# A change to a kernel

A Trainium2 kernel in raw Bass. Each change is traced through the code before it is run; then its result is given, and at the end why.

## The inputs

From the reference program:

~~~python
D_MODEL = 1024
BATCH = 1
SEQ = 1024
DEPTH = 1
DEC_BATCH = 8
DEC_SEQ = 1
PAST_LEN = 1024
PAGE_SIZE = 128
MIX_WIDTH = D_MODEL
HEAD_DIM = 64
CONV_A_WIDTH = MIX_WIDTH // 4
CONV_A_KERNEL = 31
H_DELTA = (3 * MIX_WIDTH) // (8 * HEAD_DIM)
H_FOX = (3 * MIX_WIDTH) // (8 * HEAD_DIM)
DELTA_WIDTH = H_DELTA * HEAD_DIM
FOX_WIDTH = H_FOX * HEAD_DIM
SHORT_CONV = 4
DELTA_CHUNK = 64
Q_BLOCK = 128
FORGET_BIAS_INIT = 2.0
D_FF = ((-(-8 * D_MODEL // 3) + 255) // 256) * 256
SPLITS = [
    CONV_A_WIDTH,
    2 * CONV_A_WIDTH,
    2 * CONV_A_WIDTH + 3 * DELTA_WIDTH,
    2 * CONV_A_WIDTH + 4 * DELTA_WIDTH,
    2 * CONV_A_WIDTH + 4 * DELTA_WIDTH + H_DELTA,
    2 * CONV_A_WIDTH + 4 * DELTA_WIDTH + 2 * H_DELTA,
    2 * CONV_A_WIDTH + 4 * DELTA_WIDTH + 2 * H_DELTA + 3 * FOX_WIDTH,
]
N_IN = SPLITS[-1] + H_FOX
kernel_name = 'hymba_conformer_gdn_fox_step'
~~~

The reference program's inputs, by name, type and shape:

~~~text
x_prompt: float32 [1, 1024, 1024]
x_sample: float32 [8, 1, 1024]
cache_k: float32 [1, 80, 128, 6, 64]
cache_v: float32 [1, 80, 128, 6, 64]
cache_logf: float32 [1, 80, 128, 6]
page_table: int32 [8, 8]
state_conv_a: float32 [1, 8, 30, 256]
state_conv_b: float32 [1, 8, 3, 1152]
state_delta: float32 [1, 8, 6, 64, 64]
w_in: float32 [1, 1024, 3218]
conv_a_w: float32 [1, 31, 256]
conv_a_b: float32 [1, 256]
ln_a_g: float32 [1, 256]
ln_a_b: float32 [1, 256]
conv_b_w: float32 [1, 4, 1152]
a_log: float32 [1, 6]
dt_bias: float32 [1, 6]
norm_b_g: float32 [1, 64]
f_bias: float32 [1, 6]
w_out: float32 [1, 1024, 1024]
g_pre_mix: float32 [1, 1024]
g_post_mix: float32 [1, 1024]
g_pre_ffn: float32 [1, 1024]
g_post_ffn: float32 [1, 1024]
w_gate: float32 [1, 1024, 2816]
w_up: float32 [1, 1024, 2816]
w_down: float32 [1, 2816, 1024]
~~~

## The kernel

This version passes the check below. Parts that the changes do not touch are left out, as marked.

~~~python
from contextlib import ExitStack
import concourse.bass as bass
import numpy as np
from concourse import mybir
F32 = mybir.dt.float32
F32R = mybir.dt.float32r
I32 = mybir.dt.int32
ALU = mybir.AluOpType
ACT = mybir.ActivationFunctionType
AX_X = mybir.AxisListType.X
P = 128
D = 1024
SEQ = 1024
NS = 8
T = SEQ + NS
KD = D // P
NG = 3
# ... lines 18 to 20 left out
HD = 64
H = 6
PAIRS = H // 2
DW = H * HD
# ... lines 25 to 29 left out
NC = SEQ // P
# ... lines 31 to 37 left out
NV = DW + 3 * H
FIRST_TILES = COL_BETA // P
QC_TILES = 2 * DW // P
NPROJ = FIRST_TILES + QC_TILES
T_A, T_GATE, T_QB, T_KB, T_VB, T_Z, T_QC, T_KC = 0, 2, 4, 7, 10, 13, 16, 19
# ... lines 43 to 52 left out
O_VTOK = O_CONST + 16640
O_PROJ = O_VTOK + 9 * NV * 4 + 24
O_H = O_PROJ + NPROJ * T * 4
O_W = O_H + 2 * KD * T * 4
O_END = 229344
COLS = KD * T * 4
O_FOX = O_END - 3 * NS * NPAGE * H * 4 - 1024
KV_BYTES = NPAGE * DW * 4
O_TAIL_KV = O_FOX - KV_BYTES
# ... lines 62 to 72 left out
def semaphores(nc, ctx, *names):
    got = [nc.alloc_semaphore(n) for n in names]
    ctx.own.extend(got)
    return got
def constants(nc, m):
    off = O_CONST
    def put(name, shape, dt=F32):
        nonlocal off
        t = nc.alloc_sbuf_tensor_at(name, shape, dt, offset=off)
        n = 4
        for s in shape[1:]:
            n *= s
        off += (n + 31) // 32 * 32
        return t
# ... lines 87 to 93 left out
    m.levels = put("levels", [P, 6, HD])
    m.eye64 = put("eye64", [P, HD])
    m.keep64 = put("keep64", [P, HD])
# ... lines 97 to 105 left out
    m.gates = put("gates", [P, NC + 1, 3 * H])
    m.pages = put("pages", [1, NS * NPAGE], I32)
    m.gb = put("gb", [P, 2, NC, 2, PAIRS])
    m.cums = put("cums", [P, NC, 2 * PAIRS])
    m.exps = put("exps", [P, 3, NC, 2 * PAIRS])
    m.beta_exp = put("beta_exp", [P, NC, 2 * PAIRS])
    m.first_rows = put("first_rows", [P, 2, 2 * PAIRS, HD])
    assert off <= O_VTOK, off
def fox_sample_tensors(nc, m):
    at = nc.alloc_sbuf_tensor_at
# ... lines 116 to 122 left out
    assert off + 192 + PAIRS * NS * 2 * 4 <= O_END
    m.fs_den = at("fs_den", [P, NS * H], F32, offset=off)
    m.fs_out = at("fs_out", [P, PAIRS, NS, 2], F32, offset=off + 192)
    m.fs_p_wide = at("fs_p_wide", [P, NS * NPAGE * H + 32 - H], F32, offset=O_FOX + 2 * NS * NPAGE * H * 4)
# ... lines 127 to 132 stand in the diff
    mid = O_PROJ + 2 * COLS
    m.o_first = (1, 2, 3, 0, 4, 5, 6, 7)
    in_first = 6
    lo_at = [far + KD * D * 4 + k * 4096 if k < in_first else mid + 16384 + (k - in_first) * 4096 for k in range(KD)]
    assert lo_at[in_first - 1] + 4096 <= O_END and lo_at[KD - 1] + 4096 <= O_H
    assert lo_at[3] + 4096 <= O_FOX
# ... lines 139 to 150 left out
def load_rows(eng, m, c, to, signal):
    for e in range(2):
        src = m.rows_dram[e, :, c].unsqueeze(0).broadcast_to([HD, 2, 2 * PAIRS * HD])
        eng.dma_start(to[e * HD:(e + 1) * HD].rearrange("p k n t -> p k (n t)"), src).then_inc(signal, 16)
# ... lines 155 to 157 left out
class RowNorm:
    def __init__(self, nc, ctx, tag, off):
        at = nc.alloc_sbuf_tensor_at
        self.sums, self.mean, self.root, self.work = [
            at(f"{tag}_{t}", [P, NC + 1], F32, offset=off + n * 64) for n, t in enumerate(("sums", "mean", "root", "work"))]
        self.squared, self.with_eps, self.rooted, self.inverted, self.chain = semaphores(
            nc, ctx, *[f"{tag}_{n}" for n in ("squared", "with_eps", "rooted", "inverted", "chain")])
        self.steps = 0
    def square(self, act, src, junk, c, n):
        act.activation(junk, src, ACT.Square, accum_out=self.sums[0:n, c:c + 1]).then_inc(self.squared, 1)
    def take_root(self, act, batch, c, n, count=1):
        act.wait_ge(self.with_eps, batch + 1)
        act.activation(self.root[0:n, c:c + count], self.mean[0:n, c:c + count], ACT.Sqrt).then_inc(self.rooted, 1)
# ... lines 171 to 174 left out
    def invert(self, dve, batch, c, n, count=1):
        r, w, mean = [t[0:n, c:c + count] for t in (self.root, self.work, self.mean)]
# ... lines 177 to 212 left out
        at = nc.alloc_sbuf_tensor_at
        self.raw = [at(f"{tag}_raw{s}", [P, KD, P], F32, offset=off + s * 4096) for s in range(2)]
        self.lo = [at(f"{tag}_wlo{s}", [P, KD, P], F32R, offset=off + s * 4096) for s in range(2)]
        self.hi = [at(f"{tag}_whi{s}", [P, KD, P], F32R, offset=off + 8192 + s * 4096) for s in range(2)]
        self.end = off + 16384
def load_norm_rows(nc, m, h_hi, h_lo):
    with Phase(nc) as ctx:
        at = nc.alloc_sbuf_tensor_at
# ... lines 221 to 238 left out
        ps = ctx.enter_context(nc.psum_tensor("ps_rows", [P, 4, 512], F32))
# ... lines 240 to 421 left out
def project_and_convolve(nc, m, h_hi, h_lo, begun):
    with Phase(nc) as ctx:
        at = nc.alloc_sbuf_tensor_at
# ... lines 425 to 433 left out
        R = NC + 1
# ... lines 435 to 481 left out
        k_rows = [at("pc_k_rows", [P, 4, P], F32, offset=ring.end), k_rows_far]
# ... lines 483 to 488 left out
        (w_hi, w_lo, multiplied, act_out, conv_links, b_conv, b_raw, silu_done, squared, u_done, zeroed, a_conv,
         a_samples, b_samples, states_in, sum_rooted, sum_inverted, a_squared, a_eps, a_rooted,
         a_inverted, a_centred, a_scaled, filled, emptied_dve, emptied_act, chain, stored, a_stored, b_stored) = semaphores(
             nc, ctx, *["pc_" + n for n in (
                 "w_hi", "w_lo", "multiplied", "act_out", "conv_links", "b_conv", "b_raw", "silu_done", "squared", "u_done",
                 "zeroed", "a_conv", "a_samples", "b_samples", "states_in",
                 "sum_rooted", "sum_inverted", "a_squared", "a_eps", "a_rooted", "a_inverted", "a_centred", "a_scaled",
                 "filled", "emptied_dve", "emptied_act", "chain", "stored", "a_stored", "b_stored")])
        k_stored = semaphores(nc, ctx, *[f"pc_k_stored{b0}" for b0 in range(2)])
# ... lines 498 to 503 stand in the diff
        w_b = lambda j, tap, n=1: m.cols_b[:, 9 * tap + j:9 * (tap + n - 1) + j + 1:9]
        flat = lambda t: t.rearrange("p b g h -> p (b g h)")
        spread_heads = lambda v: v.unsqueeze(1).broadcast_to([P, R, H])
        raw_gates = m.vtok[:, :, DW:NV]
        slots = {}
        slots[0, 3] = [("own_v",)]
        slots[0, 5], slots[0, 6] = [("state_a",)], [("state_b",)]
        slots[5, 4] = [("a_rows",)]
        slots[8, 5] = [("page_bias",)]
        for j in range(6):
            slots[6 + j, 1] = [("sums", j)]
        slots[11, 6], slots[12, 3], slots[13, 4] = [[("b_rows", g)] for g in range(3)]
        for g in range(NG):
            slots[12, 5 + g] = [("inv", g)]
        for n in range(18):
            slots[(13, 6 + n) if n < 2 else (14 + (n - 2) // 8, (n - 2) % 8)] = [("spread", n // NG, n % NG)]
        slots[16, 0], slots[16, 6], slots[16, 7], slots[17, 7] = [("gates",)], [("cums",)], [("c_sum",)], [("c_rows",)]
        slots[17, 1] = [("own_q",)]
        for g in range(NG):
            slots[18, 1 + g] = [("mean", g)]
        slots[17, 4], slots[17, 6] = [[("k_rows", 0, b0)] for b0 in range(2)]
        slots[18, 5], slots[18, 7] = [[("k_rows", 1, b0)] for b0 in range(2)]
        slots[19, 2] = [("a_sums",)]
# ... lines 527 to 536 stand in the diff
            count = len([i for i in range(n + 1) if on_dve(i) == on_dve(n)])
            eng.wait_ge(emptied_dve if on_dve(n) else emptied_act, count)
        def wait_taken(eng, s):
# ... lines 540 to 543 left out
        with nc.Block() as block:
            @block.sync
            def _(sp):
# ... lines 547 to 556 left out
                wait_emptied(sp, number["c_rows",])
                sp.dma_start(m.c_dram[:], cum_rows[:, 0]).then_inc(m.c_stored, 16)
                for k in range(2):
                    for e in range(2):
                        sp.dma_start(m.rows_dram[e, k].rearrange("c (n t) -> (c n) t", t=HD),
# ... lines 562 to 567 stand in the diff
                sp.wait_ge(a_stored, 16 * 2)
                sp.wait_ge(b_stored, 16 * 2)
                for b0 in range(2):
                    sp.wait_ge(k_stored[b0], 16 * PAIRS)
                sp.wait_ge(k_own_stored, 16)
            @block.gpsimd
            def _(pool):
# ... lines 575 to 582 left out
                pool.dma_start(m.o_f_p[0, 0].rearrange("(c p) h -> p c h", p=P), m.gates[:, 0:NC, 0:H]).then_inc(
                    gates_stored, 16)
                pool.dma_start(m.o_f_s[0, :, 0], m.gates[0:NS, NC, 0:H]).then_inc(gates_stored, 16)
                wait_emptied(pool, number["a_rows",])
                pool.dma_start(m.o_conv_a_p[0, 0], a_rows[0:KA - 1]).then_inc(a_stored, 16)
                pool.dma_start(m.o_conv_a_s[0, :, KA - 2], a_rows[KA - 1:KA - 1 + NS]).then_inc(a_stored, 16)
# ... lines 589 to 594 stand in the diff
                    kind, what = side_work[n][0], side_work[n][1:]
                    bank = side[n % 2]
                    if n >= 2:
# ... lines 598 to 638 left out
                    elif kind == "spread":
                        j, g = what
                        wait_emptied(pe, number["inv", NG - 1])
# ... lines 642 to 669 left out
                    elif kind == "gates":
                        pe.wait_ge(gates_done, 1)
                        for k in range(2):
                            into = bank[:, k * NC * H:(k + 1) * NC * H].rearrange("p (c b i) -> p c b i", b=2, i=PAIRS)
# ... lines 674 to 677 left out
                    elif kind == "cums":
                        wait_emptied(pe, number["gates",])
# ... lines 680 to 682 left out
                    elif kind == "c_sum":
                        logf = m.gates[:, 0:NC, 0:H]
# ... lines 685 to 689 left out
                    elif kind == "c_rows":
                        wait_emptied(pe, number["c_sum",])
                        wait_emptied(pe, number["cums",])
# ... lines 693 to 698 stand in the diff
                            last = pe.transpose(bank[0:NS, j * P:(j + 1) * P], m.proj[:, T_KC + j, SEQ:T], m.ident[:])
                    elif kind == "own_q":
                        wait_taken(pe, QUERIES[2])
                        for j in range(PAIRS):
                            last = pe.transpose(bank[0:NS, j * P:(j + 1) * P], m.proj[:, T_QC + j, SEQ:T], m.ident[:])
                    else:
                        pe.wait_ge(own_done, 1)
# ... lines 706 to 708 left out
                    last.then_inc(filled, 1)
                for s in range(N):
# ... lines 711 to 714 left out
                    for k in range(KD):
# ... lines 716 to 719 left out
                        if k == KD - 1:
                            last.then_inc(multiplied, 1)
# ... lines 722 to 724 left out
            def _(act):
                def cut(s):
                    act.wait_ge(w_in[s % 2], 16 * (s // 2 + 1))
                    if s >= 2:
                        act.wait_ge(multiplied, s - 1)
                    act.copy(ring.hi[s % 2][:], ring.raw[s % 2][:]).then_inc(w_hi, 1)
                def take(s):
                    act.wait_ge(multiplied, s + 1)
# ... lines 733 to 740 left out
                def silu(j):
                    act.wait_ge(b_conv, j + 1)
                    act.activation(m.proj[:, T_QB + j], m.proj[:, T_QB + j], ACT.Silu).then_inc(silu_done, 1)
                    if j < 6:
                        act.wait_ge(silu_done, j + 1)
                        if j >= 2:
                            act.wait_ge(filled, number["sums", j - 2] + 1)
# ... lines 748 to 750 left out
                def empty(*what):
                    n = number[what]
                    act.wait_ge(filled, n + 1)
                    return side[n % 2]
# ... lines 755 to 783 left out
                for s in range(1, N):
# ... lines 785 to 797 left out
                    if s == 19:
                        act.wait_ge(filled, number["spread", 5, NG - 1] + 1)
                        take(s - 1)
                    if s in (20, 21):
                        act.wait_ge(filled, number["a_sums",] + 1)
# ... lines 803 to 805 left out
                    if s == 5:
                        act.wait_ge(gates_done, 1)
                        act.copy(a_rows[:], empty("a_rows")[0:KA - 1 + NS, 0:CA]).then_inc(emptied_act, 1)
                    if s - 1 in CONV:
                        silu(s - 1 - CONV[0])
                    if s == 8:
                        act.copy(flat(m.fs_logf[:]), empty("page_bias")[:, 0:NS * NPAGE * H]).then_inc(emptied_act, 1)
                    if s == 11:
                        wait_emptied(act, number["sums", 5])
# ... lines 815 to 823 left out
                    if s == 13:
                        wait_emptied(act, number["b_rows", 2])
                        act.dma_start(m.o_conv_b_p[0, 0], b_rows[0:KB - 1]).then_inc(b_stored, 16)
                        act.dma_start(m.o_conv_b_s[0, :, KB - 2], b_rows[KB - 1:KB - 1 + NS]).then_inc(b_stored, 16)
                    if s == 16:
                        act.activation(m.exps[:].rearrange("p k c n -> p (k c n)"), empty("cums")[:, 0:3 * NC * H],
                                       ACT.Exp).then_inc(cum_exps, 1)
                        act.mul(neg_c[:], empty("c_sum")[:, 0:NC * H].rearrange("p (t h) -> p h t", h=H), -1.0 / SCALE).then_inc(
                            emptied_act, 1)
                    if s == 17:
                        act.mul(m.fs_q_rows[:], empty("own_q")[0:NS, 0:DW], SCALE).then_inc(emptied_act, 1)
                        out_rows(0, 0)
                        out_rows(0, 1)
                        act.copy(cum_rows[:].rearrange("p k t -> p (k t)"), empty("c_rows")[0:H * NC, 0:3 * P]).then_inc(
                            emptied_act, 1)
                    if s == 18:
                        for j in range(2):
                            act.wait_ge(a_centred, 2 * NG)
                            act.activation(sq_a[:, j], gate[:, j], ACT.Square).then_inc(a_squared, 1)
                        out_rows(1, 0)
                        out_rows(1, 1)
# ... lines 845 to 850 stand in the diff
                        act.copy(own_k_rows[:], empty("own_k")[0:NS, 0:DW]).then_inc(emptied_act, 1)
                        wait_emptied(act, number["own_k",])
                        act.dma_start(m.o_k_s[0, :, 0].rearrange("b h d -> b (h d)"), own_k_rows[:]).then_inc(
                            k_own_stored, 16)
                    if s == 21:
                        act.copy(m.fs_own_all[:], empty("own")[:, 0:NS * H]).then_inc(emptied_act, 1)
                        act.wait_ge(a_scaled, 2 * NG)
# ... lines 858 to 863 stand in the diff
                step = Chain(dve, chain)
                links = [0]
# ... lines 866 to 890 left out
                def conv(s):
# ... lines 892 to 898 left out
                    dve.wait_ge(multiplied, s + 1)
# ... lines 900 to 911 left out
                def empty(*what):
                    n = number[what]
                    dve.wait_ge(filled, n + 1)
                    return side[n % 2]
                def sums(j):
                    to = small[:, 0].rearrange("p (c n) -> p c n", c=CHUNKS)[:, :, 2 * j:2 * j + 2]
                    dve.tensor_scalar(to, empty("sums", j)[:, 0:2 * CHUNKS].rearrange("p (c n) -> p c n", c=CHUNKS), 1e-6,
                                      None, ALU.add).then_inc(emptied_dve, 1)
                def lower_inverse(g):
                    bank, n = empty("inv", g), 512 if g < 2 else NS
                    dve.wait_ge(inv_hi, g + 1)
                    cols = slice(g * 512, g * 512 + n)
# ... lines 924 to 960 left out
                for s in range(1, N):
# ... lines 962 to 987 left out
                    if s == 20:
                        for g in range(NG):
                            bank, n = empty("a_spread", g), 512 if g < 2 else NS
                            cols = slice(g * 512, g * 512 + n)
# ... lines 992 to 1002 left out
                        dve.tensor_copy(m.gb[:].rearrange("p k c b i -> p (k c b i)"), empty("gates")[:, 0:2 * NC * H]).then_inc(
                            emptied_dve, 1)
# ... lines 1005 to 1033 left out
                    elif s in (16, 17):
                        tap_some(4)
                        assert s == 16 or done[0] == 2 * KA, done
                        if s == 16:
                            dve.wait_ge(cum_exps, 1)
                            dve.tensor_copy(m.cums[:].rearrange("p c n -> p (c n)"), empty("cums")[:, 0:NC * H]).then_inc(
                                emptied_dve, 1)
                            wait_emptied(dve, number["gates",])
# ... lines 1042 to 1050 left out
                    if s == 19:
                        dve.tensor_scalar(small_a[:, 0], empty("a_sums")[:, 0:CHUNKS], 1.0 / CA, LN_EPS, ALU.mult,
                                          ALU.add).then_inc(emptied_dve, 1)
# ... lines 1054 to 1070 stand in the diff
                n *= d
            n = (n + 31) // 32 * 32
            space = next(s for s in spaces if s[0] + n <= s[1])
            t = at("dl_" + name, shape, dt, offset=space[0])
# ... lines 1075 to 1087 stand in the diff
        u = put("u", tile)
        neg_w = put("neg_w", tile)
# ... lines 1090 to 1096 stand in the diff
        update, out = 6, 7
        half = lambda e: slice(e * HD, (e + 1) * HD)
        LEVELS = 5
        PIECES = ((0, 3), (3, 6), (6, 8))
        pair_up = [(n, e) for n in range(2 * PAIRS) for e in range(2)]
        names = ("state_zero", "keep_ready", "qd_ready", "diff_added", "gram_done", "rows_done", "uw_done", "ws_done", "s_done",
                 "o_done", "q_spread", "q_exp_done", "decay_done", "u_copied", "w_copied", "o_copied", "q_copied",
                 "beta_decayed", "lt_done", "qk_done", "ke_done", "kd_done", "vb_done", "v_new_done", "s_added", "keys_used",
                 "first_masked", "tt_init", "q_zeroed", "q_high", "q_low")
        (state_zero, keep_ready, qd_ready, diff_added, gram_done, rows_done, uw_done, ws_done, s_done,
         o_done, q_spread, q_exp_done, decay_done, u_copied, w_copied, o_copied, q_copied,
         beta_decayed, lt_done, qk_done, ke_done, kd_done, vb_done, v_new_done, s_added, keys_used,
         first_masked, tt_init, q_zeroed, q_high, q_low) = semaphores(nc, ctx, *["dl_" + n for n in names])
        slot_names = ("x_done", "tt_done", "x_copied", "t_added", "t_turned")
        x_done, tt_done, x_copied, t_added, t_turned = [
            semaphores(nc, ctx, *[f"dl_{n}{s}" for s in range(2)]) for n in slot_names]
        keys_in = semaphores(nc, ctx, *[f"dl_keys_in{p}" for p in range(3)])
        scored = semaphores(nc, ctx, *[f"dl_scored{p}" for p in range(3)])
        tokens = lambda c, n: slice(c * P + n // PAIRS * HD, c * P + n // PAIRS * HD + HD)
# ... lines 1116 to 1122 stand in the diff
            def _(sp):
                def load(b, p):
                    pages = [sp.value_load(m.pages[0:1, b * NPAGE + g:b * NPAGE + g + 1], min_val=0, max_val=NPHYS - 1)
                             for g in range(*PIECES[p])]
                    if b > 0:
                        sp.wait_ge(scored[p], b)
# ... lines 1129 to 1135 stand in the diff
                        if p == 1 and b + 2 < NC:
                            sp.wait_ge(q_exp_done, b + 1)
                            sp.wait_ge(beta_decayed, b + 1)
                            load_rows(sp, m, b + 2, rows[b % 2], m.rows_in[b % 2])
# ... lines 1140 to 1144 left out
            def _(act):
# ... lines 1146 to 1154 left out
                def query_decay(c):
                    act.wait_ge(m.rows_in[c % 2], 32 * (c // 2 + 1))
                    if c >= 4:
                        act.wait_ge(o_done, 2 * (c - 4) + 2)
                    act.activation(qd[c % 4][:], rows[c % 2][:, 0], ACT.Exp).then_inc(q_exp_done, 1)
                def exponents(c):
                    act.wait_ge(diff_added, c + 1)
                    act.activation(decay[:], decay[:], ACT.Exp).then_inc(decay_done, 1)
# ... lines 1163 to 1170 left out
                        act.wait_ge(v_new_done, 2 * c)
                    act.mul(neg_w[:], heads(stage[1]), -1.0).then_inc(w_copied, 1)
                def copy_out(c):
# ... lines 1174 to 1179 stand in the diff
                    if lo is not None:
                        copy_x(lo, 1)
                    if hi is not None:
# ... lines 1183 to 1201 left out
            def _(pool):
                over_t = lambda v: v.unsqueeze(2).broadcast_to(tile)
                over_n = lambda v: v.unsqueeze(1).broadcast_to(tile)
                def keep(c):
                    if c > 0:
                        pool.wait_ge(qk_done, c)
                    pool.tensor_tensor(decay[:], over_n(m.keep64[:]), over_t(m.cums[:, c]), ALU.subtract).then_inc(
                        keep_ready, 1)
                    pool.wait_ge(keep_ready, c + 1)
                    pool.wait_ge(m.rows_in[c % 2], 32 * (c // 2 + 1))
                    pool.tensor_tensor(decay[:], decay[:], rows[c % 2][:, 0], ALU.add).then_inc(diff_added, 1)
                def first_t(c):
                    turned = tt[c % 3][:, 1]
                    pool.wait_ge(lt_done, c + 1)
                    if c >= 3:
                        pool.wait_ge(uw_done, c - 2)
                    pool.tensor_tensor(turned, lt[c % 3][:], over_n(m.levels[:, 0]), ALU.mult).then_inc(first_masked, 1)
                    pool.wait_ge(first_masked, c + 1)
                    pool.tensor_tensor(turned, turned, over_n(m.eye64[:]), ALU.add).then_inc(tt_init, 1)
# ... lines 1221 to 1227 left out
                def scale_decay(c):
                    pool.wait_ge(decay_done, c + 1)
                    if c > 0:
                        pool.wait_ge(lt_done, c)
                    pool.tensor_tensor(beta_decay[:], decay[:], rows[c % 2][:, 1], ALU.mult).then_inc(beta_decayed, 1)
                def decay_queries(c):
                    pool.wait_ge(q_exp_done, c + 1)
                    q = m.proj[:, T_QB:T_QB + PAIRS, c * P:(c + 1) * P].rearrange("p i (b t) -> p b i t", b=2)
# ... lines 1236 to 1243 stand in the diff
                    if lo is not None:
                        multiply_keys(lo, 0)
                    if new is not None:
# ... lines 1247 to 1249 left out
                    if new is not None and new + 1 < NC:
                        keep(new + 1)
# ... lines 1252 to 1254 left out
                        decay_queries(new)
            @block.vector
            def _(dve):
# ... lines 1258 to 1263 stand in the diff
                def turn_first(c):
                    dve.wait_ge(tt_init, c + 1)
                    dve.transpose(flat(c, 0), flat(c, 1)).then_inc(t_turned[c % 2], 1)
                def take_level(c, lv):
                    s = c % 2
                    dve.wait_ge(tt_done[s], of_level(c, lv))
                    dve.wait_ge(t_turned[s], of_turn(c, lv - 1))
                    if lv == LEVELS:
                        dve.copy_predicated(tt[c % 3][:, 1], chosen(lv), heads(2 * s + 1)).then_inc(t_added[s], 1)
                        return
                    dve.copy_predicated(tt[c % 3][:, 0], chosen(lv), heads(2 * s)).then_inc(t_added[s], 1)
                def turn_t(c, lv):
                    dve.wait_ge(t_added[c % 2], of_level(c, lv))
                    dve.transpose(flat(c, 1), flat(c, 0)).then_inc(t_turned[c % 2], 1)
# ... lines 1278 to 1304 left out
                def new_lower(c):
                    dve.wait_ge(gram_done, c + 1)
                    dve.wait_ge(beta_decayed, c + 1)
                    if c >= 3:
                        dve.wait_ge(x_done[(c - 3) % 2], of_level(c - 3, LEVELS))
                    dve.tensor_tensor(of_tile(lt[c % 3][:]), grams[:, :, :, 1], of_tile(beta_decay[:]),
                                      ALU.mult).then_inc(lt_done, 1)
# ... lines 1312 to 1376 left out
            def _(pe):
                def lower_times_t(c, lv):
                    s = c % 2
                    if lv == 1:
                        pe.wait_ge(t_turned[s], of_turn(c, 0))
                    else:
                        pe.wait_ge(t_added[s], of_level(c, lv - 1))
                    for n, e in pair_up:
                        last = pe.matmul(heads(2 * s)[half(e), n], lt[c % 3][half(e), n], tt[c % 3][half(e), 0, n], start=True,
                                         stop=True)
                    last.then_inc(x_done[s], 1)
# ... lines 1388 to 1401 left out
                def spread_query(c):
                    pe.wait_ge(q_low, 1)
                    j, e = divmod(c, 2)
                    pe.matmul(ps[:, 2 * (c % 2) + 1, 0:DW], m.head_hl[:, j, e * HD:e * HD + 1].to_broadcast([P, P]),
                              q_hl[:], start=True, stop=True).then_inc(q_spread, 1)
                def gram(c):
# ... lines 1408 to 1413 left out
                    for n, e in pair_up:
                        i = n % PAIRS
                        into = ps[half(e), stage[n // PAIRS], i * P:(i + 1) * P].rearrange("p (k t) -> p k t", k=2)
# ... lines 1417 to 1442 left out
                def from_state(c, b):
# ... lines 1444 to 1453 left out
                    pe.wait_ge(qd_ready, c + 1)
# ... lines 1455 to 1461 left out
                def from_values(c, b):
# ... lines 1463 to 1468 left out
                    for i in range(PAIRS):
                        for e in range(2):
                            last = pe.matmul(heads(out)[half(e), b * PAIRS + i], v_new[half(e), i],
# ... lines 1472 to 1479 stand in the diff
                        lower_times_t(hi, 4)
                    if done is not None:
# ... lines 1482 to 1509 left out
def attend(nc, m):
    with Phase(nc) as ctx:
        at = nc.alloc_sbuf_tensor_at
# ... lines 1513 to 1519 left out
        def put(name, shape, dt=F32):
            nonlocal off
            t = at("at_" + name, shape, dt, offset=off)
            n = 4
            for d in shape[1:]:
                n *= d
            off += (n + 31) // 32 * 32
            return t
# ... lines 1528 to 1533 left out
        rows = put("rows", [P, DW])
# ... lines 1535 to 1563 left out
        ps = ctx.enter_context(nc.psum_tensor("at_ps", [P, 8, 512], F32))
# ... lines 1565 to 1613 left out
        HL = ("tot", "inv")
# ... lines 1615 to 1619 left out
        for what in opening:
# ... lines 1621 to 1644 left out
        def wait_emptied(eng, what):
            n = place[what]
            eng.wait_ge(emptied_act if by_act[n] else emptied_dve, sum(a == by_act[n] for a in by_act[:n + 1]))
        with nc.Block() as block:
# ... lines 1649 to 1731 left out
            def _(pe):
# ... lines 1733 to 1744 left out
                def fill(n):
# ... lines 1746 to 1772 left out
                    elif kind == "dx":
# ... lines 1774 to 1778 left out
                        for c in range(2):
                            b = 2 * k + c
                            into = bank[:, c * DW // 2:(c + 1) * DW // 2].rearrange("p (i d) -> p i d", i=PAIRS)
# ... lines 1782 to 1876 left out
            def turned(eng, copy, n):
# ... lines 1878 to 1885 left out
            def _(act):
# ... lines 1887 to 1891 left out
                def empty(n):
                    what, bank = items[n], bank_of(n)
                    kind = what[0]
                    if kind == "turn":
                        turned(act, act.copy, n).then_inc(emptied_act, 1)
                        return
                    wait_filled(act, what)
                    if kind == "v":
                        last = act.mul(v_rows[:], bank[0:NS, 0:DW], -1.0)
                    elif kind == "ab":
                        for e in range(2):
                            last = act.copy(ab_all[half(e)], bank[half(e), 0:NS * 2 * H].rearrange(
                                "p (b k i e) -> p e b k i", b=NS, k=2, e=2)[:, e])
                    elif kind == "o":
                        cols = slice(SEQ + NS // 2 * what[1], SEQ + NS // 2 * (what[1] + 1))
                        last = act.copy(m.yT[:, 2:2 + PAIRS, cols], bank[:, 0:PAIRS * NS // 2].rearrange(
                            "p (m b) -> p m b", m=PAIRS))
                    elif kind == "values":
                        s = what[1]
                        if s > 0:
                            wait_filled(act, ("rows", s - 1))
                        last = act.copy(rows[:], bank[:, 0:DW])
                    else:
                        s = what[1]
                        for i in range(PAIRS):
                            taken = bank[:, i * P:(i + 1) * P].rearrange("p (c h) -> p c h", h=32)
                            last = act.copy(m.fs_out[:, i, QUAD * s:QUAD * (s + 1)], taken[:, :, 2 * i:2 * i + 2])
                    last.then_inc(emptied_act, 1)
# ... lines 1920 to 1950 left out
                for u in range(U):
                    mine = [n for n in of_step[u] if by_act[n] or items[n][0] in HL]
# ... lines 1953 to 1968 left out
            def _(dve):
# ... lines 1970 to 1996 left out
                def empty(n):
# ... lines 1998 to 2028 left out
                    elif kind == "sums":
                        i = what[1]
                        if i < PAIRS:
                            into = small[:, 0, 0:NC * H].rearrange("p (c h) -> p c h", h=H)[:, :, 2 * i:2 * i + 2]
                            sums = bank[:, 0:2 * NC].rearrange("p (c e) -> p c e", e=2)
                        else:
                            into, sums = small[:, 0, NC * H:], bank[:, 0:H]
# ... lines 2036 to 2083 left out
                for u in range(U):
                    mine = [n for n in of_step[u] if not by_act[n]]
# ... lines 2086 to 2103 left out
def mix_and_feed(nc, m):
    with Phase(nc) as ctx:
        at = nc.alloc_sbuf_tensor_at
# ... lines 2107 to 2114 left out
        TH = T // 2
        TQ = TH // 2
        KH = KD // 2
        BLOCK = KH * TH * 4
        STAT = KH * P * 4
# ... lines 2120 to 2151 left out
        sums = [at(f"ff_sum{n}", [P, KH, P], F32, offset=mid + n * STAT) for n in range(4)]
# ... lines 2153 to 2157 left out
        kept = far + 4 * BLOCK
# ... lines 2159 to 2187 left out
        ps = ctx.enter_context(nc.psum_tensor("mf_ps", [P, 8, 512], F32))
        bank = lambda b: ps[:, b]
# ... lines 2190 to 2278 left out
        with nc.Block() as block:
            @block.sync
            def _(sp):
# ... lines 2282 to 2366 left out
                for t, c in enumerate(end_order):
                    out = m.o_y_p[0, c * P:(c + 1) * P] if c < NC else m.o_y_s[:, 0]
                    if t == LAST_TWO[1]:
                        for part in range(2):
                            cols = slice(part * 512, (part + 1) * 512)
# ... lines 2372 to 2454 left out
            def _(act):
# ... lines 2456 to 2460 left out
                def cut_own(p):
                    c = chunk_at[p]
                    cols = slice(c * P, min((c + 1) * P, TH))
# ... lines 2464 to 2605 left out
            def _(dve):
# ... lines 2607 to 2616 left out
                def cut_own(p):
                    c = chunk_at[p]
                    cols = slice(c * P, min((c + 1) * P, TH))
# ... lines 2620 to 2848 left out
            def _(pe):
                def mix(p):
# ... lines 2851 to 2854 left out
                    into = wide(rows_banks(p), n)
# ... lines 2856 to 3005 left out
def program(nc, m):
    at = nc.alloc_sbuf_tensor_at
# ... lines 3008 to 3013 left out
    m.rows_in = [nc.alloc_semaphore(f"delta_rows_in{s}") for s in range(2)]
    m.final_state_stored = nc.alloc_semaphore("final_state_stored")
    m.first_bias = [at(f"first_bias{e}", [P, SEQ], F32, offset=O_TAIL_KV + e * SEQ * 4) for e in range(2)]
# ... lines 3017 to 3022 stand in the diff
    h_lo = at("h_lo", [P, KD, T], F32R, offset=O_H + COLS)
    begun = load_norm_rows(nc, m, h_hi, h_lo)
    m.proj = at("proj", [P, NPROJ, T], F32, offset=O_PROJ)
    m.yT = at("yT", [P, KD, T], F32, offset=O_H)
# ... lines 3027 to 3092 left out
~~~

## The check

Each version is built for the chip and then run in the instruction-level simulator with its race detector on. The run must end, and the outputs must be finite and agree with the reference within bounds. A version can fail by a data race, a semaphore race, a deadlock, NaN or inf, wrong values, a read of memory that it has not written, or a refusal by the build. The simulator fills memory that was never written with NaN and refuses most reads of bytes that still belong to an earlier tile.

## Change 1, to the kernel above

~~~diff
--- before.py
+++ after.py
@@ -127,6 +127,21 @@
     m.fs_p = m.fs_p_wide[:, 0:NS * NPAGE * H].rearrange("p (b g h) -> p b g h", b=NS, g=NPAGE)
     m.fs_keys = at("fs_keys", [P, NPAGE, DW], F32, offset=O_TAIL_KV)
     m.logf_in = nc.alloc_semaphore("fs_logf_in")
+def first_delta_tensors(nc, m):
+    tile = [P, 2 * PAIRS, HD]
+    size = 2 * PAIRS * HD * 4
+    at = nc.alloc_sbuf_tensor_at
+    m.d_tt0 = at("d_tt0", [P, 2, 2 * PAIRS, HD], F32, offset=O_PROJ + T_A * T * 4)
+    m.d_qd0 = at("d_qd0", tile, F32, offset=O_PROJ + T_A * T * 4 + 2 * size)
+    m.d_lt0 = at("d_lt0", tile, F32, offset=O_W)
+    m.d_qk0 = at("d_qk0", tile, F32, offset=O_W + size)
+    last_z = O_PROJ + (T_Z + PAIRS - 1) * T * 4
+    m.d_decay0 = at("d_decay0", tile, F32, offset=last_z + 256)
+    m.d_beta_decay0 = at("d_beta_decay0", tile, F32, offset=last_z + 256 + size)
+    m.d_second_rows = at("d_second_rows", [P, 2, 2 * PAIRS, HD], F32, offset=O_W + 8192)
+    m.d_near = O_PROJ + T_A * T * 4 + 3 * size
+    m.d_far = O_W + 2 * size
+    assert 2 * size <= 4096 and 2 * size <= T * 4
 def output_weights(nc, m):
     at = nc.alloc_sbuf_tensor_at
     far = O_H + COLS
@@ -498,6 +513,10 @@
         args, exps, ones, logs, gates_done, later_summed, own_done, k_own_stored, gates_stored, inv_hi, head_cut = semaphores(
             nc, ctx, *["gt_" + n for n in ("args", "exps", "ones", "logs", "done", "later_summed", "own_done", "k_own_stored", "stored", "inv_hi", "head_cut")])
         cum_exps, beta_exp_done = semaphores(nc, ctx, "gt_cum_exps", "gt_beta_exp")
+        (first_kept, first_argued, first_decayed, first_scaled, first_q_exp, first_qd, first_lower, first_qk, first_chosen,
+         first_t_done) = semaphores(nc, ctx, *["d0_" + n for n in (
+             "kept", "argued", "decayed", "scaled", "q_exp", "qd", "lower", "qk", "chosen", "t_done")])
+        of_half = lambda t, b: t[:, b * PAIRS:(b + 1) * PAIRS]
         grouped = lambda v: v.rearrange("p (g t) -> p g t", g=NG)
         group = lambda g: slice(g * TG, (g + 1) * TG)
         w_a = lambda j, tap, n=1: m.cols_a[:, CONV_A_W + 2 * tap + j:CONV_A_W + 2 * (tap + n - 1) + j + 1:2]
@@ -527,10 +546,12 @@
         slots[19, 4], slots[19, 6] = [[("k_rows", 2, b0)] for b0 in range(2)]
         for g in range(NG):
             slots[20, 1 + g] = [("a_spread", g)]
-        slots[20, 6] = [("own_k",)]
+        slots[19, 7] = [("own_k",)]
+        for half_of in range(2):
+            slots[20, 5 + half_of] = [("gram", half_of)]
         slots[21, 3] = [("own",)]
         side_work = [what for key in sorted(slots) for what in slots[key]]
-        ON_DVE = ("sums", "inv", "spread", "mean", "a_sums", "a_spread", "gates", "cums")
+        ON_DVE = ("sums", "inv", "spread", "mean", "a_sums", "a_spread", "gates", "cums", "gram")
         number = {what: n for n, what in enumerate(side_work)}
         on_dve = lambda n: side_work[n][0] in ON_DVE
         def wait_emptied(eng, n):
@@ -562,6 +583,8 @@
                                      cum_rows[:, 1 + k, e * HD:(e + 1) * HD]).then_inc(m.rows_stored, 16)
                 sp.wait_ge(m.rows_stored, 16 * 4)
                 load_rows(sp, m, 0, m.first_rows, m.rows_in[0])
+                sp.wait_ge(multiplied, 21)
+                load_rows(sp, m, 1, m.d_second_rows, m.rows_in[1])
                 sp.wait_ge(m.c_stored, 16)
                 sp.wait_ge(stored, 16 * 4)
                 sp.wait_ge(gates_stored, 16 * 2)
@@ -589,6 +612,27 @@
                 pool.wait_ge(b_samples, 2)
                 pool.wait_ge(a_samples, 2)
                 pool.memset(inv_hl[:].bitcast(F32), 0.0).then_inc(zeroed, 1)
+                over_t = lambda v: v.unsqueeze(2).broadcast_to([P, 2 * PAIRS, HD])
+                over_n = lambda v: v.unsqueeze(1).broadcast_to([P, 2 * PAIRS, HD])
+                pool.wait_ge(m.rows_in[0], 32)
+                pool.wait_ge(filled, number["k_rows", 1, 0] + 1)
+                wait_emptied(pool, number["cums",])
+                pool.tensor_tensor(m.d_decay0[:], over_n(m.keep64[:]), over_t(m.cums[:, 0]), ALU.subtract).then_inc(
+                    first_kept, 1)
+                pool.wait_ge(first_kept, 1)
+                pool.tensor_tensor(m.d_decay0[:], m.d_decay0[:], m.first_rows[:, 0], ALU.add).then_inc(first_argued, 1)
+                pool.wait_ge(first_decayed, 1)
+                pool.tensor_tensor(m.d_beta_decay0[:], m.d_decay0[:], m.first_rows[:, 1], ALU.mult).then_inc(first_scaled, 1)
+                pool.wait_ge(first_q_exp, 1)
+                q = m.proj[:, T_QB:T_QB + PAIRS, 0:P].rearrange("p i (b t) -> p b i t", b=2)
+                mine = m.d_qd0[:].rearrange("p (b i) t -> p b i t", b=2)
+                pool.tensor_tensor(mine, mine, q, ALU.mult).then_inc(first_qd, 1)
+                turned = m.d_tt0[:, 1]
+                pool.wait_ge(first_lower, 2)
+                pool.wait_ge(k_stored[1], 16 * PAIRS)
+                pool.tensor_tensor(turned, m.d_lt0[:], over_n(m.levels[:, 0]), ALU.mult).then_inc(first_chosen, 1)
+                pool.wait_ge(first_chosen, 1)
+                pool.tensor_tensor(turned, turned, over_n(m.eye64[:]), ALU.add).then_inc(first_chosen, 1)
             @block.tensor
             def _(pe):
                 def fill(n):
@@ -693,6 +737,16 @@
                         for n0, t in enumerate((neg_c[:].rearrange("p h t -> p (h t)"), m.cums[:].rearrange("p c n -> p (c n)"),
                                                 m.gb[:, 1].rearrange("p c b i -> p (c b i)"))):
                             last = pe.transpose(bank[0:H * NC, n0 * P:(n0 + 1) * P], t, m.ident[:])
+                    elif kind == "gram":
+                        b, = what
+                        wait_emptied(pe, number["spread", 2 * PAIRS - 1, NG - 1])
+                        for i in range(PAIRS):
+                            for e in range(2):
+                                rows, cols = slice(e * HD, (e + 1) * HD), slice(b * HD, (b + 1) * HD)
+                                into = bank[rows, i * P:(i + 1) * P].rearrange("p (k t) -> p k t", k=2)
+                                last = pe.matmul(into, m.proj[rows, T_KB + i, cols],
+                                                 m.proj[rows, T_QB + i:T_KB + i + 1:T_KB - T_QB, cols], start=True,
+                                                 stop=True)
                     elif kind == "own_k":
                         wait_taken(pe, KEYS[2])
                         for j in range(PAIRS):
@@ -845,6 +899,9 @@
                     if s == 19:
                         root(act, small_a, a_eps).then_inc(a_rooted, 1)
                         out_rows(2, 0)
+                        act.wait_ge(first_argued, 1)
+                        act.activation(m.d_decay0[:], m.d_decay0[:], ACT.Exp).then_inc(first_decayed, 1)
+                        act.activation(m.d_qd0[:], m.first_rows[:, 0], ACT.Exp).then_inc(first_q_exp, 1)
                         out_rows(2, 1)
                     if s == 20:
                         act.wait_ge(k_stored[0], 16 * PAIRS)
@@ -858,6 +915,7 @@
                         for j in range(2):
                             act.activation(m.yT[:, j], gate[:, j], ACT.Silu, scale=m.cols_a[:, LN_G + j:LN_G + j + 1],
                                            bias=m.cols_a[:, LN_B + j:LN_B + j + 1])
+                act.wait_ge(first_qk, 2)
                 take(N - 1)
             @block.vector
             def _(dve):
@@ -1054,17 +1112,32 @@
                         wait_emptied(dve, number["a_sums",])
                         dve.sem_inc(a_eps, 1)
                         inverse_root(dve, step, small_a, a_rooted).then_inc(a_inverted, 1)
-                    if s == 21:
+                    if s == 20:
                         wait_emptied(dve, number["own_k",])
                         wait_emptied(dve, number["own_q",])
                         step(dve.tensor_tensor(own_scored[:], own_k_rows[:], m.fs_q_rows[:], ALU.mult))
                         step(dve.tensor_reduce(own[:], own_scored[:].rearrange("p (h d) -> p h d", h=H), AX_X, ALU.add))
                         dve.tensor_tensor(own[:], own[:], m.gates[0:NS, NC, 0:H], ALU.subtract).then_inc(own_done, 1)
+                    if s == 21:
+                        dve.wait_ge(first_scaled, 1)
+                        dve.wait_ge(multiplied, s)
+                        for n in range(2):
+                            products = empty("gram", n)[:, 0:PAIRS * P].rearrange("p (i k t) -> p i k t", i=PAIRS, k=2)
+                            dve.tensor_tensor(of_half(m.d_lt0, n), products[:, :, 1], of_half(m.d_beta_decay0, n),
+                                              ALU.mult).then_inc(first_lower, 1)
+                            dve.tensor_tensor(of_half(m.d_qk0, n), products[:, :, 0], of_half(m.d_decay0, n),
+                                              ALU.mult).then_inc(first_qk, 1)
+                            dve.wait_ge(first_lower, n + 1)
+                            dve.wait_ge(first_qk, n + 1)
+                            dve.sem_inc(emptied_dve, 1)
+                        dve.wait_ge(first_chosen, 2)
+                        dve.transpose(m.d_tt0[:, 0].rearrange("p n t -> p (n t)"),
+                                      m.d_tt0[:, 1].rearrange("p n t -> p (n t)")).then_inc(first_t_done, 1)
 def delta_rule(nc, m):
     with Phase(nc) as ctx:
         at = nc.alloc_sbuf_tensor_at
         W = 2 * PAIRS * HD
-        spaces = [[O_H + KD * T * 4, O_TAIL_KV], [O_PROJ, O_PROJ + T_QB * T * 4]]
+        spaces = [[O_H + KD * T * 4, O_W], [m.d_far, O_W + 8192], [O_W + 8192 + 3072, O_TAIL_KV], [m.d_near, O_PROJ + T_QB * T * 4]]
         def put(name, shape, dt=F32):
             n = 4
             for d in shape[1:]:
@@ -1075,13 +1148,13 @@
             space[0] += n
             return t
         tile = [P, 2 * PAIRS, HD]
-        lt = [put(f"lt{n}", tile) for n in range(3)]
-        tt = [put(f"tt{s}", [P, 2, 2 * PAIRS, HD]) for s in range(3)]
+        lt = [m.d_lt0] + [put(f"lt{n}", tile) for n in range(1, 3)]
+        tt = [m.d_tt0] + [put(f"tt{s}", [P, 2, 2 * PAIRS, HD]) for s in range(1, 3)]
         x = [put(f"x{s}", tile) for s in range(2)]
         decay = put("decay", tile)
         beta_decay = put("beta_decay", tile)
-        qk = [put(f"qk{n}", tile) for n in range(4)]
-        qd = [put(f"qd{n}", tile) for n in range(4)]
+        qk = [m.d_qk0] + [put(f"qk{n}", tile) for n in range(1, 4)]
+        qd = [m.d_qd0] + [put(f"qd{n}", tile) for n in range(1, 4)]
         kd = [put(f"kd{n}", tile) for n in range(2)]
         ke = put("ke", tile)
         vb = put("vb", tile)
@@ -1090,7 +1163,7 @@
         v_new = put("v_new", [P, PAIRS, HD])
         q_rows = put("q_rows", [P, DW])
         q_hl = put("q_hl", [P, DW], F32R)
-        rows = [m.first_rows, put("second_rows", [P, 2, 2 * PAIRS, HD])]
+        rows = [m.first_rows, m.d_second_rows]
         ps = ctx.enter_context(nc.psum_tensor("dl_ps", [P, 8, 512], F32))
         heads = lambda b: ps[:, b, 0:W].rearrange("p (n t) -> p n t", n=2 * PAIRS)
         stage = (4, 5)
@@ -1116,7 +1189,7 @@
         of_level = lambda c, lv: c // 2 * LEVELS + lv
         of_turn = lambda c, lv: c // 2 * LEVELS + lv + 1
         def rounds():
-            for q in range(-1, NC + 2):
+            for q in range(NC + 2):
                 yield [c if 0 <= c < NC else None for c in (q + 1, q, q - 1, q - 2)]
         with nc.Block() as block:
             @block.sync
@@ -1129,7 +1202,6 @@
                     for g, page in zip(range(*PIECES[p]), pages):
                         sp.dma_start(m.fs_keys[:, g], m.cache_k[0, bass.ds(page, 1)].rearrange(
                             "a t h d -> (a t) (h d)")).then_inc(keys_in[p], 16)
-                load_rows(sp, m, 1, rows[1], m.rows_in[1])
                 for b in range(NS):
                     for p in range(3):
                         load(b, p)
@@ -1174,6 +1246,8 @@
                     act.wait_ge(o_done, 2 * c + 2)
                     act.copy(m.yT[:, 2:2 + PAIRS, c * P:(c + 1) * P].rearrange("p i (b t) -> p i b t", b=2),
                              ps[:, out, 0:W].rearrange("p (b i t) -> p i b t", b=2, i=PAIRS)).then_inc(o_copied, 1)
+                act.sem_inc(decay_done, 1)
+                act.sem_inc(q_exp_done, 1)
                 act.wait_ge(q_zeroed, 1)
                 act.copy(q_hl[0:NS], m.fs_q_rows[:]).then_inc(q_high, 1)
                 for new, lo, hi, done in rounds():
@@ -1236,8 +1310,14 @@
                     mine = qd[c % 4][:].rearrange("p (b i) t -> p b i t", b=2)
                     pool.tensor_tensor(mine, mine, q, ALU.mult).then_inc(qd_ready, 1)
                 pool.memset(q_hl[:].bitcast(F32), 0.0).then_inc(q_zeroed, 1)
-                keep(0)
+                pool.sem_inc(keep_ready, 1)
+                pool.sem_inc(diff_added, 1)
+                pool.sem_inc(beta_decayed, 1)
+                pool.sem_inc(first_masked, 1)
+                pool.sem_inc(tt_init, 1)
+                pool.sem_inc(qd_ready, 1)
                 pool.memset(m.state[:], 0.0).then_inc(state_zero, 1)
+                keep(1)
                 for new, lo, hi, done in rounds():
                     if new is not None:
                         scale_decay(new)
@@ -1258,6 +1338,9 @@
                 over_t = lambda v: v.unsqueeze(2).broadcast_to(tile)
                 chosen = lambda lv: m.levels[:, lv].bitcast(I32).unsqueeze(1).broadcast_to(tile)
                 flat = lambda c, k: tt[c % 3][:, k].rearrange("p n t -> p (n t)")
+                dve.sem_inc(qk_done, 1)
+                dve.sem_inc(lt_done, 1)
+                dve.sem_inc(t_turned[0], 1)
                 dve.wait_ge(q_high, 1)
                 dve.tensor_tensor(q_hl[32:32 + NS], m.fs_q_rows[:], q_hl[0:NS].bitcast(F32), ALU.subtract).then_inc(q_low, 1)
                 dve.wait_ge(state_zero, 1)
@@ -1472,8 +1555,12 @@
                                              qk[c % 4][half(e), b * PAIRS + i], start=False, stop=True,
                                              skip_group_check=True)
                     last.then_inc(o_done, 1)
+                pe.sem_inc(gram_done, 1)
                 for new, lo, hi, done in rounds():
-                    if lo is not None:
+                    if lo == 0:
+                        lower_times_t(lo, 1)
+                        spread_query(lo)
+                    elif lo is not None:
                         spread_query(lo)
                         lower_times_t(lo, 1)
                     if hi is not None:
@@ -3017,6 +3104,7 @@
     m.first_bias_in = nc.alloc_semaphore("first_bias_in")
     constants(nc, m)
     m.vtok = at("vtok", [P, NC + 1, NV], F32, offset=O_VTOK)
+    first_delta_tensors(nc, m)
     fox_sample_tensors(nc, m)
     output_weights(nc, m)
     h_hi = at("h_hi", [P, KD, T], F32R, offset=O_H)
~~~

### Trace

1. The hunks in order:
   - `first_delta_tensors` names fixed places. `d_tt0` (3072 B) and `d_qd0` (1536 B) sit at T_A. `d_lt0` and `d_qk0` sit at O_W, and `d_second_rows` at O_W+8192. `d_decay0` and `d_beta_decay0` sit at last Z tile +256.
   - Ten `d0_` semaphores are added.
   - `own_k` moves from (20,6) to (19,7). Two `gram` items enter at (20,5) and (20,6), emptied by DVE.
   - SP loads rows of chunk 1 after `multiplied` 21.
   - Pool computes decay, beta decay, qd and the masked T of chunk 0.
   - PE gains the gram fill. ACT gains two Exp and a `first_qk` wait before `take(N - 1)`.
   - DVE moves `own` to s 20, and builds lt, qk and the transpose at s 21.
   - `delta_rule` gets new spaces, reuses the tensors, starts rounds at q=0 and pre-increments semaphores. PE swaps two calls at lo=0.

2. Sizes. A tile is 6*64*4 = 1536 B. `d_decay0` and `d_beta_decay0` span last_z+256 to +3328, inside 4128. T_A use is 4608 B, so it enters tile T_A+1, and `d_near` starts exactly at 4608. `d_lt0` and `d_qk0` end at O_W+3072, which equals `d_far`. `d_second_rows` ends at O_W+11264, which is where the third space begins. The printed `put` calls of the delta phase come to about 37 KB. The first space alone is COLS = 33024 B, the last 11904 B and the second 5120 B, so they fit without the third. A few puts are left out, but the margin is large.

3. Do O_W writes hit live weights? If the ring starts at O_W (its offset line is left out), `raw`/`lo` slot 0 is O_W..+4096 and `hi` slot 0 is O_W+8192..+12288. Slot 0 serves even s. N = 22, so its last use is s=20, done at `multiplied` 21. DVE has `dve.wait_ge(multiplied, s)` with s=21, and SP has `sp.wait_ge(multiplied, 21)`. Tile 21 uses slot 1. Both writes come after the last slot 0 read.

4. Side banks. The order near the end is k_rows(1,1), a_sums, k_rows(2,0), k_rows(2,1), own_k, a_spread 0..2, gram 0, gram 1, own. Each fill needs item n-2 emptied. own_k needs k_rows(2,0), which ACT empties at s 19 before it waits for `first_argued`. a_spread 0 needs k_rows(2,1), emptied right after the Exps. a_spread 1 needs own_k, emptied by ACT at s 20. gram 0 and 1 need a_spread 1 and 2, emptied by DVE at s 20. own needs gram 0, emptied by DVE at s 21.

5. Does DVE at s 20 or 21 close a cycle? a_spread 1 waits for ACT's own_k copy, which waits only for fill (19,7) and `k_stored[0]`, a DMA semaphore. The moved own block then waits for own_k and own_q, both emptied by ACT. At s 21 DVE waits for `first_scaled` (pool, after ACT's `first_decayed` at s 19) and for tiles through 20. PE reaches `multiplied` 21 before own at (21,3). No cycle shows.

6. Does the ACT wait at s 19 block its own supplier? `first_argued` needs `rows_in[0]` 32, which SP issues after c_rows is emptied by ACT at s 17. Even the own_k fill at (19,7) needs only `out_rows(2, 0)` and the take of `KEYS[2]` on ACT, both placed before the wait. Pool's other waits, `filled` k_rows(1,0) at (18,5) and cums at s 16, are earlier.

7. Counting `emptied_dve`: DVE empties a_spread 0..2, then gram 0 and 1, in the same order as the numbers. Each gram uses one `sem_inc` after waits for `first_lower` and `first_qk` at n+1. The increment therefore follows completion of both PSUM reads, not merely their dispatch. The earlier a_spread increments belong to instructions ahead in DVE's strict FIFO.

8. Gram arithmetic. The slice `T_QB + i:T_KB + i + 1:3` gives tiles 4+i and 7+i: k=0 is the query, k=1 the key. The stationary operand is the key, 64 rows by 64 tokens, into 64 partitions of half e. DVE takes k=1 times beta decay into lt and k=0 times decay into qk, matching `new_lower`'s `grams[:, :, :, 1]`. Each product has one PSUM input, and 3*128*4 = 1536 B fits in a 2 KiB bank. The two halves write different quadrants. The fill waits for spread (5,2), the last normalisation of Q and K. Pool touches only SBUF.

9. Pool chain: `first_kept` separates the two writes of `d_decay0`. ACT's exp waits for `first_argued`, `first_scaled` follows `first_decayed`, and `first_qd` follows `first_q_exp`. `d_qd0` reads `first_rows` after pool's `rows_in[0]` wait. The mask waits for `first_lower` 2, and the eye add for `first_chosen` 1. DVE transposes after 2.

10. Can `take(N - 1)` overwrite live decay? If it is the last Z tile, its writer is held by `act.wait_ge(first_qk, 2)`. The second qk product is later in DVE's FIFO than both lt products, and pool's read ended before `first_scaled`. Closed for both tensors. The earlier tenant of that tile is in left-out lines; pool waits for fill (18,5) before the first write.

11. Is T_A free? The A taps end by s 17 (`done[0] == 2 * KA`), and ACT at s 18 waits for `a_centred`. The ACT write to `d_qd0` at s 19 comes after `root`, which needs `a_eps`, itself after a_sums is emptied, so even squares kept there would be consumed. `d_tt0` additionally waits for `k_stored[1]` 48, all three far stores. The exact places of `k_rows_far` and `sq_a` are left out. The residual risk is `out_rows(2, 1)` against `d_qd0`.

12. Delta counts. Each removed chunk 0 act with a printed increment has a replacement by the same engine: keep_ready, diff_added, beta_decayed, first_masked, tt_init, qd_ready (pool); decay_done, q_exp_done (ACT); qk_done, lt_done, t_turned[0] (DVE); gram_done (PE). `keep(1)` waits for qk_done 1, then keep_ready 2 = 1+1, then rows_in[1] 32 (two DMAs of 16). `exponents(1)` needs diff_added 2, and `scale_decay(1)` needs decay_done 2 and lt_done 1. All are reachable.

13. A middle chunk: `keep(2)` needs rows_in[0] 64. SP's b=0 load waits for q_exp_done 1 and beta_decayed 1, already given. It overwrites `first_rows`, whose chunk 0 readers finished in the preceding phase: `first_scaled` and `first_q_exp` are waited on there. The last trip at q = NC+1 is unchanged.

14. At lo=0 PE runs `lower_times_t(0, 1)`, needing t_turned[0] ≥ of_turn(0,0) = 1, into bank 0. `spread_query(0)` writes bank 1 afterwards. Level 1 does not use bank 1, so the swap only lets PE begin before q_low. The T data itself came from the DVE transpose of the previous phase.

15. Weighing: no printed line gives a fault. The riskiest access is the reuse of the last Z tile and T_A during projection. `act.wait_ge(first_qk, 2)` closes its later side; its earlier side rests on the `filled`, `k_stored[1]` and `a_eps` waits, with some tenants unseen. If it fails, a race there is the likeliest form. The forecast is a pass.

Verdict before the run: it passes the check (chance of passing: 77 in 100).

### Result

The version failed with a data race.

~~~text
RaceCondition: Single-core race (core 0)
WRITE(fs_keys_92) without proper synchronization with prior op READ(dl_q_hl_4621) which is DVE instruction #346, but this WRITE is only synchronized with DVE instructions through #345. The current op is SDMA packets on HWDGE queue of SP (qSPDynamicHW) engines 0,1,2,3,4,5,6,7,8,9,10,11,12,13,14,15 (#38 on engine 0).
Prior Instruction I-5965 : DVE TensorTensor wait:S[dl_q_high]>=1 out=[dt.float32r@dl_q_hl_4621_set+12288:[[384, 8], [1, 384]]] in=[dt.float32@fs_q_rows_86_set:[[384, 8], [1, 384]], dt.float32@dl_q_hl_4621_set:[[384, 8], [1, 384]]] op=AluOpType.subtract  update:S[dl_q_low]++1
Current Instruction I-4656 :  SP DMACopy out=[dt.float32@fs_keys_92_set:[[3072, 128], [1, 384]], R64[SP_bcreg0_lo:SP_bcreg0_hi]] in=[dt.float32@in_cache_k_dram_set:R[SP_tmp_4654][[384, 128], [1, 384]], R64[SP_bcreg0_lo:SP_bcreg0_hi]] queue=qSPDynamicHW mode=Copy oob_is_err=True cce_op=AluOpType.bypass single_packet=False ant_dge_precooked=True  update:S[dl_keys_in0]+=16
~~~

## Trying a fix

SP's first `fs_keys` page load overwrites bytes that DVE #346 still reads as `dl_q_hl`; SP is ordered only through DVE #345. `O_TAIL_KV` is 211424. First fit fills `O_H + COLS` to `O_W` exactly, so `neg_w`, `q_rows` and `q_hl` enter `[m.d_far, O_W + 8192]`, with `q_hl` at `O_W+6144..+7680`. That line drops the old bound `O_TAIL_KV`, and the overlap implies `O_W` above 203744. The `lo_at` assert gives at most 205024. So `d_second_rows` at `O_W + 8192` also lies wholly inside `fs_keys`. Both need bytes below `O_TAIL_KV`: `O_W+3072..+6144` suits the rows. It likely reaches the ring's slot 1, read by tile 21, hence a wait for all N tiles. The delta puts must then stop at `O_TAIL_KV`.

~~~diff
--- before.py
+++ after.py
@@ -139,7 +139,7 @@
     m.d_decay0 = at("d_decay0", tile, F32, offset=last_z + 256)
     m.d_beta_decay0 = at("d_beta_decay0", tile, F32, offset=last_z + 256 + size)
-    m.d_second_rows = at("d_second_rows", [P, 2, 2 * PAIRS, HD], F32, offset=O_W + 8192)
+    m.d_second_rows = at("d_second_rows", [P, 2, 2 * PAIRS, HD], F32, offset=O_W + 2 * size)
     m.d_near = O_PROJ + T_A * T * 4 + 3 * size
-    m.d_far = O_W + 2 * size
+    m.d_far = O_W + 4 * size
     assert 2 * size <= 4096 and 2 * size <= T * 4
 def output_weights(nc, m):
@@ -584,5 +584,5 @@
                 sp.wait_ge(m.rows_stored, 16 * 4)
                 load_rows(sp, m, 0, m.first_rows, m.rows_in[0])
-                sp.wait_ge(multiplied, 21)
+                sp.wait_ge(multiplied, N)
                 load_rows(sp, m, 1, m.d_second_rows, m.rows_in[1])
                 sp.wait_ge(m.c_stored, 16)
@@ -1138,5 +1138,5 @@
         at = nc.alloc_sbuf_tensor_at
         W = 2 * PAIRS * HD
-        spaces = [[O_H + KD * T * 4, O_W], [m.d_far, O_W + 8192], [O_W + 8192 + 3072, O_TAIL_KV], [m.d_near, O_PROJ + T_QB * T * 4]]
+        spaces = [[O_H + KD * T * 4, O_W], [m.d_far, O_TAIL_KV], [m.d_near, O_PROJ + T_QB * T * 4]]
         def put(name, shape, dt=F32):
             n = 4
~~~

The rows end at most at 211168, and no delta put can now reach `fs_keys`. `neg_w`, `q_rows` and `q_hl` move to `d_near`, taking 4608 of its 11904 B. PE's tile 21 needs nothing from the chunk 1 rows, so SP's longer wait should close no cycle. The risks are the unseen ring offset and a later fault in the delta phase that the race hid, such as a count after the skipped first round. Chance of passing: 82 in 100.

The patched version passed the check.

The run confirms that the new places and bounds remove the reported race; the patched version was not run on a chip. It cures the fault, and keeps the early load of chunk 1's rows, though this now waits for tile 21 and gives up its overlap with those matmuls. That wait rests on the left-out ring offset, so its need is unproven. No hunk was tested alone. Loading these rows in `delta_rule`, as before, would have needed no wait for tile 21, but alone it would have moved neither `q_hl` nor the rows off `fs_keys`.

## Why change 1 failed

The rule is that two tensors that are live together need disjoint bytes, and two that share bytes without being live together need an ordering. It follows from the code, and the message shows the missing order: SP's first key load has no wait, since `if b > 0:` guards it. Before the change the delta space beside `fs_keys` ended at its start, and by first fit the second rows lay in the other space, at `O_PROJ`. In change 1 the same key loads also write over the second rows.

A chip would be harmed: keys may replace query rows before `spread_query` reads them, or DVE's write may damage page 0.

The trace in hindsight. Step 2 went wrong. It says that the `put` calls "fit without the third", which holds for their lengths, but it never compared `O_W + 8192` with `O_TAIL_KV`, the bound the removed line had used. Its remark that a few puts are left out was false: every `put` call of the delta phase is printed in the code or the diff, so the place of `q_hl` relative to `O_W` could be worked out. It also passed over the third space `[O_W + 8192 + 3072, O_TAIL_KV]`, whose start lies above its end.

Step 3 checked O_W only against the weight ring, not against `fs_keys`, which is live in the delta phase. Step 13 looked at SP's b=0 loads for `rows` and semaphores, but not at where the unguarded key writes land.

Step 15's "no printed line gives a fault" is therefore false, and its riskiest places, T_A and the last Z tile, were not the one reported. The patched version leaves both in use and passes. Before the run the value of `O_CONST` was not printed, and the assert on `lo_at` bounds `O_W` only from above; a likely 16 KiB DMA scratch below `O_CONST` would have pointed to the overlap.

To carry over. When a change splits an allocator's free range or fixes a tensor at a new offset, compare both ends of each new range with every tensor live in that phase, not only the total bytes, and where two share bytes look for an ordering between their accesses. A space whose start may exceed its end is a sign that a neighbouring bound has been crossed.
